# A change to a kernel

A Trainium2 kernel in raw Bass. Each change is traced through the code before it is run; then its result is given, and at the end why.

## The inputs

From the reference program:

~~~python
D_MODEL = 1024
BATCH = 1
SEQ = 256
DEPTH = 2
CHUNK = 64
N_MIXERS = 2
RMS_EPS = 1e-6
SWA_WINDOW = 128
SWA_CHUNKS = SWA_WINDOW // CHUNK
A_HEADS = 16
A_KV_HEADS = 4
A_GROUP = A_HEADS // A_KV_HEADS
A_HEAD_DIM = 64
A_Q_DIM = A_HEADS * A_HEAD_DIM
A_KV_DIM = A_KV_HEADS * A_HEAD_DIM
A_QKV_DIM = A_Q_DIM + 2 * A_KV_DIM
B_QK_HEADS = 8
B_V_HEADS = 16
B_HEAD_DIM = 128
B_QK_DIM = B_QK_HEADS * B_HEAD_DIM
B_V_DIM = B_V_HEADS * B_HEAD_DIM
B_CONV_DIM = 2 * B_QK_DIM + B_V_DIM
B_IN_DIM = B_CONV_DIM + B_V_DIM + 2 * B_V_HEADS
CONV_WIDTH = 4
D_FF_DENSE = 2816
N_EXPERTS = 8
TOP_K = 2
D_FF_EXPERT = 3584
kernel_name = 'hybrid_swa_sink_gdn_moe_trunk'
_drawn_inputs = setup_inputs
def setup_inputs(seed: int = 0) -> dict:
    key = jax.random.key(seed)
    ks = jax.random.split(key, 24)
    n_a = (DEPTH + 1) // 2
    n_b = DEPTH // 2
    f32 = jnp.float32
    def w(k, shape, fan_in):
        return jax.random.normal(k, shape, f32) * (fan_in ** -0.5)
    dt = jnp.exp(jax.random.uniform(ks[9], (n_b, B_V_HEADS), f32, np.log(1e-3), np.log(1e-1)))
    return {
        'x': jax.random.normal(ks[0], (BATCH, SEQ, D_MODEL), f32),
        'norm_g': 1.0 + 0.02 * jax.random.normal(ks[1], (DEPTH, 2, D_MODEL), f32),
        'final_norm_g': 1.0 + 0.02 * jax.random.normal(ks[2], (D_MODEL,), f32),
        'attn_w_qkv': w(ks[3], (n_a, D_MODEL, A_QKV_DIM), D_MODEL),
        'attn_b_qkv': 0.02 * jax.random.normal(ks[4], (n_a, A_QKV_DIM), f32),
        'attn_sinks': 0.5 * jax.random.normal(ks[5], (n_a, A_HEADS), f32),
        'attn_w_o': w(ks[6], (n_a, A_Q_DIM, D_MODEL), A_Q_DIM),
        'dn_w_in': w(ks[7], (n_b, D_MODEL, B_IN_DIM), D_MODEL),
        'dn_conv_w': w(ks[8], (n_b, CONV_WIDTH, B_CONV_DIM), CONV_WIDTH),
        'dn_a_log': jnp.log(jax.random.uniform(ks[10], (n_b, B_V_HEADS), f32, 1.0, 16.0)),
        'dn_dt_bias': dt + jnp.log(-jnp.expm1(-dt)),
        'dn_norm_g': 1.0 + 0.02 * jax.random.normal(ks[11], (n_b, B_HEAD_DIM), f32),
        'dn_w_o': w(ks[12], (n_b, B_V_DIM, D_MODEL), B_V_DIM),
        'ffn_w_gate': w(ks[13], (n_a, D_MODEL, D_FF_DENSE), D_MODEL),
        'ffn_w_up': w(ks[14], (n_a, D_MODEL, D_FF_DENSE), D_MODEL),
        'ffn_w_down': w(ks[15], (n_a, D_FF_DENSE, D_MODEL), D_FF_DENSE),
        'moe_w_router': w(ks[16], (n_b, D_MODEL, N_EXPERTS), D_MODEL),
        'moe_w_gate': w(ks[17], (n_b, N_EXPERTS, D_MODEL, D_FF_EXPERT), D_MODEL),
        'moe_w_up': w(ks[18], (n_b, N_EXPERTS, D_MODEL, D_FF_EXPERT), D_MODEL),
        'moe_w_down': w(ks[19], (n_b, N_EXPERTS, D_FF_EXPERT, D_MODEL), D_FF_EXPERT),
    }
def setup_inputs(seed=0):
    import zlib
    import numpy as np
    out = dict(_drawn_inputs(seed))
    spreads = {}
    factors = {}
    for name, (base, spread) in spreads.items():
        noise = np.random.default_rng([zlib.crc32(name.encode()), seed]).standard_normal(out[name].shape)
        drawn = base * np.exp(spread * noise) if base else spread * noise
        out[name] = jnp.asarray(drawn.astype(out[name].dtype))
    for name, factor in factors.items():
        out[name] = (out[name] * factor).astype(out[name].dtype)
    return out
~~~

## The kernel

This version passes the check below. Parts that the changes do not touch are left out, as marked.

~~~python
from contextlib import ExitStack
import numpy as np
import concourse.bass as bass
from concourse import mybir
ALU = mybir.AluOpType
ACT = mybir.ActivationFunctionType
F32 = mybir.dt.float32
F32R = mybir.dt.float32r
I32 = mybir.dt.int32
U32 = mybir.dt.uint32
AX_X = mybir.AxisListType.X
P = 128
SEQ = 256
TB = SEQ // P
D = 1024
# ... lines 16 to 32 left out
TILE, TILES = 32, 3
SLOTS = TILE * TILES
# ... lines 35 to 41 left out
def table():
# ... lines 43 to 52 left out
    parts["iota32"] = j % TILE + 0 * i
    parts["dump"] = np.where(j < TILES, 4 * (2 * SEQ + TILE * j + i % TILE), 0) + i // TILE
    at, out = 0, []
# ... lines 56 to 67 left out
def trunk(nc, x, norm_g, final_norm_g, w_qkv, b_qkv, sinks, w_o, w_in, conv_w, a_log, dt_bias, dn_norm_g,
          dn_w_o, f_gate, f_up, f_down, w_router, e_gate, e_up, e_down, tab, ali, out):
    sems = {}
    psum = nc.alloc_psum_tensor("banks", [P, 8 * 512], F32)
    bank = [psum[:, n * 512:(n + 1) * 512] for n in range(8)]
    products = psum[:, 0:TILES * 512].rearrange("p (t c) -> p t c", t=TILES)
    base = (nc.sbuf_base + 63) // 64 * 64
    KB = 1024
    def at(name, n, kb, dt=F32, parts=P):
# ... lines 77 to 83 left out
    X = at("X", TB * D, 112)[:, :].rearrange("p (b d) -> p b d", b=TB)
    tabs = at("tabs", 10 * P, 120)
    par = at("par", 964, 128)
    S = at("S", GH * BH, 131.875)[:, :].rearrange("p (h d) -> p h d", h=GH)
# ... lines 88 to 132 left out
    next_rows = at("next_rows", 2 * TILES, W0 + 30.25, I32)
    gather_rows = next_rows[:, TILES:2 * TILES]
    scatter_rows = at("scatter_rows", TILES, W0 + 30.3125, I32)
    dest = at("dest", TB * TURNS, W0 + 30.5)[:, :].rearrange("p (b e) -> p b e", b=TB)
    tilerow = at("tilerow", TB * TURNS * 2 * TILES, W0 + 30.75)[:, :].rearrange("p (b e t) -> p b e t", b=TB, t=2 * TILES)
# ... lines 138 to 142 left out
    xg = xg_rows[:, :].rearrange("p (t k s) -> p t k s", t=TILES, k=KT)
    ylast = at("ylast", TILES * 256, W0 + 26)
    yrow = at("yrow", TILES * 256, W0 + 33)
    zeros = at("zeros", D, W0 + 0)
    chosen = at("chosen", 2 * TB * D, W0 + 0)[:, :].rearrange("p (k b d) -> p k b d", k=2, b=TB)
    esil = at("esil", TILES * 512, W0 + 36)[:, :].rearrange("p (t c) -> p t c", t=TILES)
    ehid = at("ehid", TILES * 256, W0 + 57)
    ehT = [at(f"ehT{n}", TILES * 256, W0 + 60 + 3 * n) for n in range(2)]
    selr = at("selr", TB * TILES * P, W0 + 54)[:, :].rearrange("p (b t s) -> p b t s", b=TB, t=TILES)
    selTr = at("selTr", TB * TILES * P, W0 + 66)
    late = at("late", 2 * P, W0 + 70)
    iota32, dump = late[:, 0:P], late[:, P:P + 2 * TILES]
# ... lines 155 to 177 left out
    cmb = small(TB)
# ... lines 179 to 183 left out
    own, earlier = ranks[:, 0:3 * NE], ranks[:, 3 * NE:6 * NE]
# ... lines 185 to 192 left out
    with ExitStack() as ctx:
        def sem(name):
            if name not in sems:
                sems[name] = ctx.enter_context(nc.semaphore(name))
            return sems[name]
# ... lines 198 to 278 left out
        LAST_BANKS = (6, 7, 0, 1, 2, 3, 4, 5)
# ... lines 280 to 299 left out
        def _(sp):
            x_rows = x[0].rearrange("(b p) d -> p b d", p=P)
            sp.dma_start(ident, tab[:, 0:P]).then_inc(ident_loaded, 16)
            sp.dma_start(X[:, :, 0:D // 2], x_rows[:, :, 0:D // 2]).then_inc(x_loaded, 16)
            sp.dma_start(grow[:, :], norm_g.rearrange("l n (k p) -> (l n k) p", p=P)).then_inc(sem("rows_loaded"), 16)
            sp.dma_start(cwrow[:, :], conv_w[0].rearrange("w (t c) -> (w t) c", c=P)).then_inc(sem("rows_loaded"), 16)
            sp.dma_start(X[:, :, D // 2:], x_rows[:, :, D // 2:]).then_inc(x_late, 16)
# ... lines 307 to 394 left out
        def _(pool):
# ... lines 396 to 471 left out
            def body(it, last):
# ... lines 473 to 476 left out
                for t in range(TILES):
# ... lines 478 to 480 left out
                if not last:
# ... lines 482 to 484 left out
                    for t in range(TILES):
# ... lines 486 to 499 left out
        def _(act):
# ... lines 501 to 521 left out
            def sum_squares():
                for b in range(TB):
                    i = act.activation(squares[:, b, :], X[:, b, :], ACT.Square, accum_out=ms[:, b:b + 1])
# ... lines 525 to 640 left out
            for g in range(GROUPS):
# ... lines 642 to 680 left out
                for lv in range(1, LEVELS):
                    u = g * (LEVELS - 1) + lv - 1
                    if lv < LEVELS - 1:
                        for q in range(2):
                            act.wait_ge(*((sem("TT_ready"), 4 * (u - 1) + 2 * q + 2) if lv > 1 else (sem("TT0_ready"), 2 * g + 2)))
                            for b in range(TB):
                                n_ = slice(4 * b + 2 * q, 4 * b + 2 * q + 2)
# ... lines 688 to 693 left out
                    if more and lv == 1:
                        projected(g + 1, 1)
                    ahead(2 + lv)
                act.wait_ge(sem("wT_psum"), g + 1)
                for b in range(TB):
                    i = act.copy(wT[:, 4 * b:4 * b + 4, :], four(4 + b))
                i.then_inc(sem("wT_ready"), 1)
                for b in range(TB):
                    act.wait_ge(sem("v_psum"), g * TB + b + 1)
                    act.copy(vnew, bank[2].rearrange("p (h d) -> p h d", h=GH)).then_inc(sem("v_ready"), 1)
                    act.wait_ge(sem("o_psum"), g * TB + b + 1)
                    for h in range(GH):
                        i = act.activation(osq[:, h * P:(h + 1) * P], bank[b][:, h * P:(h + 1) * P], ACT.Square,
                                           accum_out=ss8[:, 4 * b + h:4 * b + h + 1])
                    i.then_inc(sem("sq_ready"), 1)
                    if b == 0:
                        ahead(9)
            outputs_hi(GROUPS - 1)
            hi_panels.upto(P_MOE - 1)
            for j in range(4):
                act.wait_ge(sem("hT_psum"), 13 + j)
                act.copy(hTf[:, 2 * j:2 * j + 2, :], bank[j].rearrange("p (k t) -> p k t", k=2)).then_inc(sem("hTf_ready"), 1)
            for b in range(TB):
                act.wait_ge(sem("h2_ready"), b + 1)
                act.copy(h2hi[:, b, :], H3[:, b, :]).then_inc(sem("h2hi_ready"), 1)
            def silu(used, wide_):
                n_ = 512 if wide_ else 256
                act.wait_ge(panel_used, used)
                act.activation(esil[64:P, :, 0:n_], products[0:64, :, 0:n_], ACT.Silu).then_inc(sem("esil_ready"), 1)
            def picked_rows(done):
                for h in range(2):
                    act.wait_ge(sem("pick_psum"), done + (h + 1))
                    act.copy(picked[:, h * 512:(h + 1) * 512], bank[6 + h]).then_inc(sem("picked_ready"), 1)
            def gathered_sb():
                for h in range(2):
                    act.wait_ge(sem("gath_psum"), h + 1)
                    rows_ = bank[6 + h].rearrange("p (k s) -> p k s", k=4)[:, :, 0:SLOTS]
                    act.copy(xg[:, :, 4 * h:4 * h + 4, :].rearrange("p t k i -> p k t i"),
                             rows_.rearrange("p k (t i) -> p k t i", t=TILES)).then_inc(sem("xg_ready"), 1)
            def output_row(used, dst, name):
                act.wait_ge(panel_used, used)
                act.copy(dst[:, 0:512], bank[4])
                act.copy(dst[:, 512:768], bank[5][:, 0:256]).then_inc(sem(name), 1)
            def body(it, last):
                def used(i):
                    return it * EP + (B_MOE + i)
                output_row(used(0), yrow, "yrow_ready")
                silu(used(G1 + 8), True)
                if last:
                    act.wait_ge(sem("selT_psum"), 1)
                    act.copy(selTr[:, 0:512], bank[6])
                    act.copy(selTr[:, 512:768], bank[7][:, 0:256]).then_inc(sem("selT_ready"), 1)
                silu(used(G2 + 8), True)
                silu(used(G3 + 4), False)
                if last:
                    return
                silu(used(GN + 8), True)
            act.wait_ge(sem("route_dve"), 1)
            act.activation(e2[:, 0:2], e2[:, 0:2], ACT.Exp).then_inc(sem("route_act"), 1)
            picked_rows(0)
            gathered_sb()
            silu(P_MOE + 8, True)
            act.wait_ge(sem("npass_ready"), 1)
            final = last_turn(act)
            with act.Fori(0, final) as it:
# ... lines 759 to 765 stand in the diff
            chain = [0]
            def link(i):
                chain[0] += 1
                i.then_inc(sem("dve_chain"), 1)
                dve.wait_ge(sem("dve_chain"), chain[0])
            def lo(n, v):
                if v == 0:
                    h_ = slice(0, PANEL // 2)
                    dve.wait_ge(sem("first_half_hi"), 1)
                    dve.tensor_tensor(wlo[:, h_], raw[:, h_], whi[:, h_].bitcast(F32), ALU.subtract)\
                        .then_inc(sem("first_half_lo"), 1)
                    h_ = slice(PANEL // 2, PANEL)
                    dve.wait_ge(hi_ready, 1)
                    dve.tensor_tensor(wlo[:, h_], raw[:, h_], whi[:, h_].bitcast(F32), ALU.subtract).then_inc(lo_ready, 1)
                    return
                dve.wait_ge(hi_ready, v + 1)
                dve.tensor_tensor(slot(wlo, n, SPLIT), slot(raw, n, RAW), slot(whi, n, SPLIT).bitcast(F32),
                                  ALU.subtract).then_inc(lo_ready, 1)
            lo_panels = Split(lo)
            def split_lo(norm):
                for j in range(4):
                    dve.wait_ge(sem("xhi_ready"), 4 * norm + j + 1)
                    for k in range(2 * j, 2 * j + 2):
                        s_ = slice(k * SEQ, (k + 1) * SEQ)
                        i = dve.scalar_tensor_tensor(out=xlo[:, s_], in0=bank[j][:, k % 2 * SEQ:(k % 2 + 1) * SEQ],
                                                     scalar=gcol[:, norm * KT + k:norm * KT + k + 1],
                                                     in1=xhi[:, s_].bitcast(F32), op0=ALU.mult, op1=ALU.subtract)
                    i.then_inc(sem("xlo_ready"), 1)
            def add_y(used, nth):
                for h in range(2):
                    dve.wait_ge(*((panel_used, used) if h else (sem("half_rows"), nth)))
                    for b in range(TB):
                        s_ = X[:, b, h * 512:(h + 1) * 512]
                        i = dve.tensor_tensor(s_, s_, bank[4 + 2 * b + h], ALU.add)
                    i.then_inc(sem("x_ready"), 1)
            dve.memset(spare[:, :].bitcast(F32), 0.0).then_inc(sem("spare_ready"), 1)
            dve.memset(sa[:, 0:1], 0.0).then_inc(sem("warm_ready"), 1)
            dve.memset(kT[:, :, 0:CHUNK], 0.0)
            dve.memset(vsh[0:HD, 0, :], 0.0).then_inc(sem("pads_ready"), 1)
            dve.wait_ge(sem("rows_psum"), 1)
            dve.tensor_copy(convw, bank[4][:, 4 * KT:4 * KT + P])
            dve.tensor_copy(gcol, bank[4][:, 0:4 * KT]).then_inc(sem("gcol_ready"), 1)
            dve.wait_ge(sem("gcol_ready"), 1)
            split_lo(0)
            for c in range(3):
                lo_panels.upto(min(2 * c + 3, P_WO))
                dve.wait_ge(panel_used, 2 * c + 2)
                dve.wait_ge(sem("rs_ready"), 1)
                dve.wait_ge(bias_loaded, 48)
                for b in range(TB):
                    s_ = slice(QKV_COLS[c], QKV_COLS[c] + 512)
                    i = dve.scalar_tensor_tensor(out=qkv[:, b, s_], in0=bank[4 + 2 * (c % 2) + b],
                                                 scalar=rs[:, b:b + 1], in1=bqkv[:, s_], op0=ALU.mult, op1=ALU.add)
                i.then_inc(sem("qkv_ready"), 1)
            for f in (7, 9):
                dve.wait_ge(sem("head_psum"), f + 1)
                dve.tensor_copy(head_dst(f), head_src(f)).then_inc(sem("head_sb_late"), 1)
            dve.wait_ge(bias_loaded, 48)
            sk2 = sink16.rearrange("p (j r) -> p r j", r=2)
            for r in range(2):
                i = dve.tensor_copy(sink8[r * HD:(r + 1) * HD, :], sk2[r * HD:(r + 1) * HD, r, :])
            link(i)
            def largest(n):
                dve.wait_ge(sem("score_psum"), n + 1)
                for h in range(2):
# ... lines 831 to 874 left out
            for c in range(FCH + 1):
                if c < FCH:
# ... lines 877 to 879 left out
                    for b in range(TB):
                        s_ = slice(b * 256, b * 256 + 256)
# ... lines 882 to 930 left out
            def outputs_lo(g):
                for f in range(2):
                    dve.wait_ge(sem("onhi_ready"), 2 * g + f + 1)
                    s_ = slice(f * 512, (f + 1) * 512)
                    dve.tensor_tensor(onlo[:, s_], bank[f], onhi[:, s_].bitcast(F32), ALU.subtract).then_inc(sem("onlo_ready"), 1)
            def add_outputs(g, h, first_bank):
                dve.wait_ge(panel_used, WO[g, h] + 1)
                for b in range(TB):
                    s_ = X[:, b, h * 512:(h + 1) * 512]
# ... lines 940 to 954 left out
            for g in range(GROUPS):
# ... lines 956 to 988 left out
                def shared(b, m):
                    kk = bank[2 + b].rearrange("p (k m f) -> p k m f", k=2, m=2)[:, :, m, :]
                    return kk.unsqueeze(2).broadcast_to([P, 2, 2, P])
                def by_pairs(t, b):
                    return t[:, 4 * b:4 * b + 4, :].rearrange("p (k r) f -> p k r f", r=2)
                for b in range(TB):
                    i = dve.tensor_tensor(by_pairs(A, b), shared(b, 1), by_pairs(EB, b), ALU.mult)
                i.then_inc(sem("A_ready"), 1)
                dve.wait_ge(sem("A_ready"), g + 1)
                level0 = tb_("level0").unsqueeze(1).broadcast_to([P, GH, P])
                eye = ident.unsqueeze(1).broadcast_to([P, GH, P])
                for b in range(TB):
                    dve.tensor_tensor(T[:, 4 * b:4 * b + 4, :], A[:, 4 * b:4 * b + 4, :], level0, ALU.mult)\
                        .then_inc(sem("T0_ready"), 1)
                dve.wait_ge(sem("masked"), g + 1)
                for b in range(TB):
                    i = dve.tensor_tensor(by_pairs(attnT, b), shared(b, 0), by_pairs(E, b), ALU.mult)
                i.then_inc(sem("attn_ready"), 1)
                dve.wait_ge(sem("attn_ready"), g + 1)
                for b in range(TB):
                    dve.wait_ge(sem("TT0_psum"), 2 * g + b + 1)
                    dve.tensor_tensor(TT[:, 4 * b:4 * b + 4, :], eye, bank[b].rearrange("p (n f) -> p n f", n=4), ALU.subtract)\
                        .then_inc(sem("TT0_ready"), 1)
                ahead(2)
                for lv in range(1, LEVELS):
                    u = g * (LEVELS - 1) + lv - 1
                    for q in range(2):
                        dve.wait_ge(sem("P_psum"), 2 * u + q + 1)
                        p_ = bank[2 + q][:, 0:128].rearrange("p (h f) -> p h f", h=2)
                        if lv < LEVELS - 1:
                            same = tb_(f"level{lv}")[:, 0:64].unsqueeze(1).broadcast_to([P, 2, 64])
                            i = dve.tensor_tensor(Pc[:, 2 * q:2 * q + 2, :], p_, same, ALU.mult)
                        else:
                            i = dve.tensor_copy(Pc[:, 2 * q:2 * q + 2, :], p_)
                        i.then_inc(sem("P_ready"), 1)
                    if lv == 1:
                        dve.wait_ge(sem("TT0_ready"), 2 * g + 2)
                    for q in range(2):
                        dve.wait_ge(sem("dTT_psum"), 2 * u + q + 1)
                        for b in range(TB):
                            d_ = of_blocks(bank[2 + 2 * b + q][:, 0:128].rearrange("p (h f) -> p h f", h=2), lv, None)
                            t_ = of_blocks(TT[:, 4 * b + 2 * q:4 * b + 2 * q + 2, :], lv, 1)
                            dve.tensor_tensor(t_, t_, d_, ALU.subtract).then_inc(sem("TT_ready"), 1)
                    if g and lv == 3:
                        add_outputs(g - 1, 1, lambda b, h: 6 + b).then_inc(sem("outputs_added"), 1)
                    ahead(2 + lv)
                for b in range(TB):
                    if b == 0:
                        dve.wait_ge(sem("s_psum"), g + 1)
                        dve.tensor_copy(S, bank[3].rearrange("p (h d) -> p h d", h=GH)).then_inc(sem("S_ready"), 1)
                    elif g + 1 < GROUPS:
                        z_scaled(g + 1)
                    dve.wait_ge(sem("rs_ready"), 3 + 3 * g + 2 + b)
                    o3 = otmp[b][:, :].rearrange("p (h d) -> p h d", h=GH)
                    link(dve.tensor_tensor(o3, bank[b].rearrange("p (h d) -> p h d", h=GH),
                                           r8[:, 4 * b:4 * b + 4].unsqueeze(2).broadcast_to([P, GH, BH]), ALU.mult))
                    z_ = group_part(g)[:, b, :]
                    dve.wait_ge(sem("zg_ready"), g + 1)
                    dve.tensor_tensor(z_, z_, otmp[b][:, :], ALU.mult).then_inc(sem("o_done"), 1)
                    if b == 0:
                        ahead(9)
            outputs_lo(GROUPS - 1)
            lo_panels.upto(P_MOE - 1)
            for h in range(2):
                add_outputs(GROUPS - 1, h, lambda b, h: 4 + 2 * b + h).then_inc(sem("x_ready"), 1)
            dve.wait_ge(sem("x_ready"), 6)
            for b in range(TB):
                i = dve.tensor_tensor_reduce(H3[:, b, :], X[:, b, :], X[:, b, :], 1.0, 0.0, ALU.mult, ALU.add, ms[:, b:b + 1])
            i.then_inc(sem("ms_ready"), 1)
            for h in range(2):
                i = dve.memset(bank[4 + h], 0.0)
            i.then_inc(sem("zeroed"), 1)
            dve.wait_ge(gain_loaded, 16)
            dve.wait_ge(sem("rs_ready"), 4 + 3 * GROUPS)
            for b in range(TB):
                dve.scalar_tensor_tensor(out=H3[:, b, :], in0=X[:, b, :], scalar=rs[:, b:b + 1], in1=gain3[:, :],
                                         op0=ALU.mult, op1=ALU.mult).then_inc(sem("h2_ready"), 1)
            def h2_low(b):
                dve.wait_ge(sem("h2hi_ready"), b + 1)
                dve.tensor_tensor(h2lo[:, b, :], H3[:, b, :], h2hi[:, b, :].bitcast(F32), ALU.subtract).then_inc(sem("h2lo_ready"), 1)
            def hidden(u, even, wide_, earlier_=True):
                k_, n_ = (8, 512) if wide_ else (4, 256)
                by_row = lambda t, s: t[64:P, :, s * n_ // 2:(s + 1) * n_ // 2].rearrange("p t (j k) -> p t k j", k=k_)
                eT = ehT[0 if even else 1]
                dve.wait_ge(sem("esil_ready"), u + 1)
                if earlier_:
                    dve.wait_ge(sem("ehT_ready"), u)
                for s in range(2):
                    i = dve.tensor_tensor(ehid[64 * s:64 * s + 64, 0:TILES * n_ // 2].rearrange("p (t k j) -> p t k j", t=TILES, k=k_),
                                          by_row(products, s), by_row(esil, s), ALU.mult)
                i.then_inc(sem("ehid_ready"), 1)
                dve.wait_ge(sem("ehid_ready"), u + 1)
                dve.transpose(eT[:, 0:TILES * n_ // 2], ehid[:, 0:TILES * n_ // 2]).then_inc(sem("ehT_ready"), 1)
            def select(turn):
                for b in range(TB):
                    i = dve.tensor_scalar(sel[:, b, :], tb_("iota"), pos[:, b, bass.ds(turn, 1)], None, ALU.is_equal)
                return i
            def select32(turn):
                for b in range(TB):
                    i = dve.tensor_scalar(sel32[:, b, :], iota32, pos32[:, b, bass.ds(turn, 1)], None, ALU.is_equal)
                return i
            def select_last(turn):
                for b in range(TB):
                    for t in range(TILES):
                        i = dve.tensor_scalar(selr[:, b, t, :], iota32, float(TILE * t), pos[:, b, bass.ds(turn, 1)],
                                              ALU.add, ALU.is_equal)
                i.then_inc(sem("selr_ready"), 1)
            def add_chosen():
                dve.wait_ge(sem("chosen_loaded"), 16)
                for k in range(2):
                    for b in range(TB):
                        i = dve.scalar_tensor_tensor(out=X[:, b, :], in0=chosen[:, k, b, :], scalar=gt[:, 2 * k + b:2 * k + b + 1],
                                                     in1=X[:, b, :], op0=ALU.mult, op1=ALU.add)
                    link(i)
            def body(it, last):
                if last:
                    select_last(it)
                hidden(it * ECH + 1, False, True)
                if not last:
                    dve.wait_ge(sem("numbers_read"), it + 1)
                    select32(it + 1).then_inc(sem("sel_ready"), 1)
                hidden(it * ECH + 2, True, True)
                if not last:
                    dve.wait_ge(sem("y_stored"), it * 48 + 112)
                    dve.tensor_copy(scatter_rows[:, :], next_rows[:, 0:TILES]).then_inc(sem("scatter_rows_ready"), 1)
                    dve.wait_ge(sem("scatter_rows_ready"), it + 2)
                    next_turn_rows(it + 1, it + 2).then_inc(sem("numbers_read"), 1)
                hidden(it * ECH + 3, False, False)
                if not last:
                    dve.wait_ge(sem("rows_gathered"), it * 16 * TILES + 16 * TILES + 16)
                    for t in range(TILES):
                        i = dve.transpose(xg[:, t, :, :], picked[:, t * 256:(t + 1) * 256].rearrange("p (j k) -> p k j", k=KT))
                    i.then_inc(sem("xg_ready"), 2)
                if last:
                    add_chosen()
                    return
                hidden(it * ECH + 4, True, True)
            def next_turn_rows(turn, count):
                dve.wait_ge(sem("numbers_psum"), count)
                e_ = bank[6][:, 0:TURNS * 2 * TILES].rearrange("p (e t) -> p e t", t=2 * TILES)[:, bass.ds(turn, 1), :]
                return dve.scalar_tensor_tensor(out=next_rows[:, :].unsqueeze(1), in0=e_, scalar=4.0, in1=dump.unsqueeze(1),
# ... lines 1130 to 1154 left out
            h2_low(0)
            dve.wait_ge(sem("gates_psum"), 5)
            by_block = lambda t: t.rearrange("p (b e) -> p b e", b=TB)
            dve.tensor_reduce(cnt, bank[0][:, 2 * NE:3 * NE], AX_X, ALU.max)
            link(dve.tensor_tensor(pos[:, :, 0:NE], by_block(bank[0][:, 0:TB * NE]), by_block(msk), ALU.mult))
            link(dve.tensor_scalar(pos[:, :, 0:NE], pos[:, :, 0:NE], -1.0, None, ALU.add))
            select(0).then_inc(sem("sel_ready"), 1)
            h2_low(1)
            for p in range(1, PASSES):
                dve.tensor_scalar(pos[:, :, p * NE:(p + 1) * NE], pos[:, :, 0:NE], -float(p * SLOTS), None, ALU.add)
            dve.tensor_scalar(pos[:, :, TURNS:], pos[:, :, 0:1], -float(PASSES * SLOTS), None, ALU.add)
            dve.tensor_scalar(tmp8[:, 0:1], cnt, 2.0 * SLOTS + 0.5, 1.0, ALU.is_gt, ALU.mult)
            link(dve.tensor_scalar(cnt, cnt, float(SLOTS) + 0.5, 1.0, ALU.is_gt, ALU.mult))
            link(dve.tensor_tensor(cnt, cnt, tmp8[:, 0:1], ALU.add))
            link(dve.tensor_copy(npass[:, :], cnt))
            dve.tensor_copy(cnt, cnt).then_inc(sem("npass_ready"), 1)
            dve.wait_ge(sem("late_loaded"), 16)
            dve.tensor_scalar(over1, pos, TILE - 0.5, 1.0, ALU.is_gt, ALU.mult)
            link(dve.tensor_scalar(over2, pos, 2 * TILE - 0.5, 1.0, ALU.is_gt, ALU.mult))
            link(dve.scalar_tensor_tensor(out=pos32, in0=over1, scalar=-float(TILE), in1=pos, op0=ALU.mult, op1=ALU.add))
            link(dve.scalar_tensor_tensor(out=pos32, in0=over2, scalar=-float(TILE), in1=pos32, op0=ALU.mult, op1=ALU.add))
            select32(0)
            link(dve.tensor_reduce(rowcol[:, 2:3], tb_("tri"), AX_X, ALU.add))
            for b in range(TB):
                i = dve.tensor_scalar(rowcol[:, b:b + 1], rowcol[:, 2:3], -1.0, 128.0 + b * P, ALU.mult, ALU.add)
            link(i)
            for b in range(TB):
                i = dve.tensor_scalar(dest[:, b, 0:NE], oh2[:, b * NE:(b + 1) * NE], float(SEQ), rowcol[:, b:b + 1], ALU.mult, ALU.add)
            link(i)
            for p in range(1, PASSES):
                i = dve.tensor_copy(dest[:, :, p * NE:(p + 1) * NE], dest[:, :, 0:NE])
            link(i)
            link(dve.scalar_tensor_tensor(out=dest, in0=dest, scalar=-2.0 * SEQ, in1=pos[:, :, 0:TURNS],
                                          op0=ALU.add, op1=ALU.subtract))
            lists = ((0, dest), (TILES, rowcol[:, 0:TB].unsqueeze(2).broadcast_to([P, TB, TURNS])))
            for t, rows_ in lists:
                dve.tensor_tensor(tilerow[:, :, :, t + 1], rows_, over1[:, :, 0:TURNS], ALU.mult)
                i = dve.tensor_tensor(tilerow[:, :, :, t + 2], rows_, over2[:, :, 0:TURNS], ALU.mult)
            link(i)
            for t, rows_ in lists:
                i = dve.tensor_tensor(tilerow[:, :, :, t], rows_, tilerow[:, :, :, t + 1], ALU.subtract)
            link(i)
            for t, rows_ in lists:
                i = dve.tensor_tensor(tilerow[:, :, :, t + 1], tilerow[:, :, :, t + 1], tilerow[:, :, :, t + 2], ALU.subtract)
            link(i)
            link(dve.tensor_copy(scatter_rows[:, :], dump[:, 0:TILES]))
            dve.tensor_copy(rowcol[:, 2:3], rowcol[:, 2:3]).then_inc(sem("scatter_rows_ready"), 1)
            dve.wait_ge(sem("route_act"), 1)
            link(dve.tensor_scalar(gt[:, 0:2], e2[:, 0:2], 1.0, None, ALU.add))
            link(dve.reciprocal(gt[:, 0:2], gt[:, 0:2]))
            link(dve.tensor_tensor(gt[:, 2:4], gt[:, 0:2], e2[:, 0:2], ALU.mult))
            for b in range(TB):
                e_ = slice(b * NE + NE - 1, b * NE + NE)
                i = dve.tensor_scalar(cmb[:, b:b + 1], oh1[:, e_], gt[:, b:b + 1], None, ALU.mult)
            link(i)
            for b in range(TB):
                e_ = slice(b * NE + NE - 1, b * NE + NE)
                i = dve.scalar_tensor_tensor(out=cmb[:, b:b + 1], in0=oh2[:, e_], scalar=gt[:, 2 + b:3 + b], in1=cmb[:, b:b + 1],
                                             op0=ALU.mult, op1=ALU.add)
            link(i)
            next_turn_rows(0, 1).then_inc(sem("numbers_read"), 1)
            hidden(0, True, True, False)
            dve.wait_ge(sem("npass_ready"), 1)
            final = last_turn(dve)
            with dve.Fori(0, final) as it:
# ... lines 1220 to 1231 stand in the diff
            dve.wait_ge(gain_loaded, 32)
            dve.wait_ge(sem("rs_ready"), 5 + 3 * GROUPS)
            for b in range(TB):
                dve.scalar_tensor_tensor(out=H3[:, b, :], in0=X[:, b, :], scalar=rs[:, b:b + 1], in1=gain3[:, :],
                                         op0=ALU.mult, op1=ALU.mult).then_inc(sem("h_ready"), 1)
        @block.tensor
        def _(pe):
            def triple(ps, lhs_hi, lhs_lo, n, cols, start, stop):
                wh, wl = slot(whi, n, SPLIT)[:, cols], slot(wlo, n, SPLIT)[:, cols]
                pe.matmul(ps, lhs_hi, wh, start=start, stop=False)
                pe.matmul(ps, lhs_hi, wl, start=False, stop=False)
                return pe.matmul(ps, lhs_lo, wh, start=False, stop=stop)
            def xT(k, b):
                s_ = slice(k * SEQ + b * P, k * SEQ + (b + 1) * P)
                return xhi[:, s_], xlo[:, s_]
            def use(n):
                pe.wait_ge(lo_ready, n + 1)
            def first_panel(outs):
                for k0 in (0, 2):
                    pe.wait_ge(*((lo_ready, 1) if k0 else (sem("first_half_lo"), 1)))
                    pe.wait_ge(sem("xlo_ready"), k0 // 2 + 1)
                    for b in range(TB):
                        for k in (k0, k0 + 1):
                            i = triple(outs[b], *xT(k, b), 0, slice(k * 512, (k + 1) * 512), k == 0, False)
                i.then_inc(panel_used, 1)
                return 1
            def wide_panel(n, half, outs):
                if n == 0:
                    return first_panel(outs)
                use(n)
                for b in range(TB):
                    for k in range(4):
                        kt = half * 4 + k
                        if n < 2 and b == 0 and k % 2 == 0:
                            pe.wait_ge(sem("xlo_ready"), kt // 2 + 1)
                        i = triple(outs[b], *xT(kt, b), n, slice(k * 512, (k + 1) * 512), kt == 0, kt == KT - 1)
                i.then_inc(panel_used, 1)
                return n + 1
            def narrow_panel(n, outs, norm=None):
                use(n)
                for b in range(TB):
                    for k in range(KT):
                        if norm is not None and b == 0 and k % 2 == 0:
                            pe.wait_ge(sem("xlo_ready"), 4 * norm + k // 2 + 1)
                        i = triple(outs[b], *xT(k, b), n, slice(k * 256, (k + 1) * 256), k == 0, k == KT - 1)
                i.then_inc(panel_used, 1)
                return n + 1
            def row_half(n, b, lhs, first, last):
                use(n)
                for k in range(2):
                    for h in range(2):
                        i = triple(bank[4 + 2 * b + h], *lhs(k, b), n, slice(k * 1024 + h * 512, k * 1024 + (h + 1) * 512),
                                   first and k == 0, last and k == 1)
                return i
            def last_rows(n, lhs):
                use(n)
                for h in range(2):
                    for b in range(TB):
                        for k in range(2):
                            i = triple(bank[4 + 2 * b + h], *lhs(k, b), n, slice(k * 1024 + h * 512, k * 1024 + (h + 1) * 512),
                                       False, k == 1)
                    i.then_inc(panel_used if h else sem("half_rows"), 1)
                return n + 1
            def row_panel(n, lhs, first, last):
                for b in range(TB):
# ... lines 1297 to 1320 left out
            transposed(X, 0)
# ... lines 1322 to 1396 left out
            transposed(X, 1)
            def hT(k, b):
                s_ = slice(k * SEQ + b * P, k * SEQ + (b + 1) * P)
# ... lines 1400 to 1414 left out
            transposed(X, 2)
            def beta_decay():
# ... lines 1417 to 1419 left out
                for k in range(KT):
                    s_, x_ = slice(k * 2 * VH, (k + 1) * 2 * VH), slice(k * SEQ, (k + 1) * SEQ)
# ... lines 1422 to 1437 left out
            def project(g, i):
# ... lines 1439 to 1449 left out
                if m < 2:
                    for k in range(KT):
                        if g == 0 and i == 0 and k % 2 == 0:
                            pe.wait_ge(sem("xlo_ready"), 8 + k // 2 + 1)
                        i_ = triple(bank[6 + b][:, m * 256:(m + 1) * 256], *xT(k, b), nn, slice(k * 256, (k + 1) * 256),
                                    k == 0, k == KT - 1)
                else:
                    for k in range(4):
                        kt = m % 2 * 4 + k
                        i_ = triple(bank[6 + b], *xT(kt, b), nn, slice(k * 512, (k + 1) * 512), kt == 0, kt == KT - 1)
                if b == 1:
                    i_.then_inc(panel_used, 1)
            def output(g, i, o_):
# ... lines 1463 to 1466 left out
                for k in range(4):
                    s_ = slice(k * SEQ + b * P, k * SEQ + (b + 1) * P)
                    i_ = triple(o_, onhi[:, s_], onlo[:, s_], nn, slice(k * 512, (k + 1) * 512), k == 0, k == 3)
# ... lines 1470 to 1503 left out
            for g in range(GROUPS):
# ... lines 1505 to 1578 left out
                for lv in range(1, LEVELS):
# ... lines 1580 to 1601 left out
                    for q in range(2):
                        pe.wait_ge(sem("P_ready"), 2 * u + q + 1)
                        pe.wait_ge(sem("T_ready"), 2 * u + q + 1)
                        for h in (2 * q, 2 * q + 1):
                            for b in range(TB):
                                k_ = slice(64 * b, 64 * b + 64)
# ... lines 1608 to 1645 left out
            transposed(X, 3)
# ... lines 1647 to 1660 left out
            def token_tile(first, t, q, width):
                at_ = t * width
                return bank[first + at_ // 512][TILE * q:TILE * (q + 1), at_ % 512:at_ % 512 + width]
            def gate_up(n0, done, first, end, wide_=True):
                k_, n_ = (2, 512) if wide_ else (4, 256)
                for i in range(first // 2, end // 2):
# ... lines 1667 to 1670 left out
                    for k in range(k_):
                        kt = k_ * i + k
                        for t in range(TILES):
                            for q in range(4):
                                last = pe.matmul(bank[t][TILE * q:TILE * (q + 1), 0:n_].rearrange("p (s c) -> p s c", s=2),
# ... lines 1676 to 1678 left out
            def down(n0, done, u, even, m0, m1, wide_, first, last):
                pe.wait_ge(sem("ehT_ready"), u + 1)
                eT = ehT[0 if even else 1]
                for m in range(m0, m1):
                    n = n0 + m
                    pe.wait_ge(*expert_landed(n, done))
                    w = expert_slot(n)
                    for k in range(2):
                        for t in range(TILES):
                            h_ = (t * (8 if wide_ else 4) + 2 * m + k) * TILE
                            for q in range(4):
                                at_ = k * 1024 + q * 256
                                i = pe.matmul(token_tile(4, t, q, 256), eT[:, h_:h_ + TILE], w[:, at_:at_ + 256],
                                              start=first and m == 0 and k == 0 and t % 2 == 0, stop=last and m == m1 - 1 and k == 1, skip_group_check=t % 2 == 1)
                    i.then_inc(panel_used, 1)
            def hidden_done(u):
                pe.wait_ge(sem("ehid_ready"), u + 1)
            def row_numbers():
                for b in range(TB):
                    i = pe.matmul(bank[6][:, 0:TURNS * 2 * TILES], sel32[:, b, :], tilerow[:, b, :, :].rearrange("p e t -> p (e t)"),
                                  start=b == 0, stop=b == TB - 1)
                i.then_inc(sem("numbers_psum"), 1)
            def pick(tokens):
                pe.wait_ge(sem("sel_ready"), tokens + 1)
                for h in range(2):
                    s_ = slice(h * 512, (h + 1) * 512)
                    for b in range(TB):
                        pe.matmul(bank[6 + h], sel[:, b, :], h2hi[:, b, s_], start=b == 0, stop=False)
                        i = pe.matmul(bank[6 + h], sel[:, b, :], h2lo[:, b, s_], start=False, stop=b == TB - 1)
                    i.then_inc(sem("pick_psum"), 1)
            def gather():
                by_block = picked[:, :].rearrange("p (r k) -> p k r", k=KT)
                for h in range(2):
                    pe.wait_ge(sem("picked_ready"), 2)
                    for k in range(4):
                        i = pe.transpose(bank[6 + h][:, k * P:(k + 1) * P], by_block[:, 4 * h + k], ident)
                    i.then_inc(sem("gath_psum"), 1)
            def body(it, last):
                hidden_done(it * ECH)
                gate_up(B_MOE + G1, it, 0, 8)
                pe.wait_ge(sem("yrow_ready"), it + 1)
                down(B_MOE + D0, it, it * ECH, True, 0, 3, True, True, False)
                if last:
                    pe.wait_ge(sem("selr_ready"), 1)
                    for t in range(TILES):
                        for b in range(TB):
                            k = t * TB + b
                            i = pe.transpose(bank[6 + k // 4][:, k % 4 * P:(k % 4 + 1) * P], selr[:, b, t, :], ident)
                    i.then_inc(sem("selT_psum"), 1)
                down(B_MOE + D0, it, it * ECH, True, 3, 4, True, False, False)
                if last:
                    pe.wait_ge(sem("selT_ready"), 1)
                hidden_done(it * ECH + 1)
                gate_up(B_MOE + G2, it, 0, 8)
                pe.wait_ge(sem("ehT_ready"), it * ECH + 2)
                if not last:
                    pe.wait_ge(sem("sel_ready"), it + 2)
                    row_numbers()
                down(B_MOE + D1, it, it * ECH + 1, False, 0, 4, True, False, False)
                if not last:
                    pe.wait_ge(sem("numbers_read"), it + 2)
                hidden_done(it * ECH + 2)
                gate_up(B_MOE + G3, it, 0, 4, False)
                down(B_MOE + D2, it, it * ECH + 2, True, 0, 4, True, False, False)
                if not last:
                    pe.wait_ge(sem("xg_ready"), it * 2 + 4)
                hidden_done(it * ECH + 3)
                if not last:
                    gate_up(B_MOE + GN, it, 0, 8)
                down(B_MOE + (D3_LAST if last else D3), it, it * ECH + 3, False, 0, 2, False, False, True)
            pe.wait_ge(sem("zeroed"), 1)
            pick(0)
            keep_clock(4, bank[1])
            gather()
            keep_clock(6, bank[1])
            pe.wait_ge(sem("xg_ready"), 2)
            gate_up(P_MOE, 0, 0, 4)
            pe.wait_ge(sem("scatter_rows_ready"), 1)
            row_numbers()
            gate_up(P_MOE, 0, 4, 8)
            pe.wait_ge(sem("numbers_read"), 1)
            pe.wait_ge(sem("npass_ready"), 1)
            final = last_turn(pe)
            for it in range(NE - 2):
                body(it, False)
            with pe.Fori(NE - 2, final) as it:
                body(it, False)
# ... lines 1766 to 1777 stand in the diff
_SINGLE = ["attn_w_qkv", "attn_w_o", "dn_w_in", "dn_w_o", "ffn_w_gate", "ffn_w_up", "ffn_w_down",
           "moe_w_gate", "moe_w_up", "moe_w_down"]
def kernel(**inputs):
    import concourse.bacc as _bacc
    from concourse.bass_utils import run_bass_kernel_spmd as _run
    nc = _bacc.Bacc("TRN2", target_bir_lowering=False, num_devices=1)
    arrays, args = {}, []
    def given(name, a):
        arrays[name] = a
        return nc.dram_tensor(name, a.shape, mybir.dt.from_np(a.dtype), kind="ExternalInput").ap()
    for name in _INS:
        a = given(f"in_{name}_dram", np.ascontiguousarray(inputs[name]))
        args.append(a[0] if name in _SINGLE else a)
    args.append(given("table_dram", table()))
    args.append(given("alibi_dram", alibi()))
    args.append(nc.dram_tensor("out_0_dram", (1, SEQ, D), F32, kind="ExternalOutput").ap())
    trunk(nc, *args)
    r = _run(nc, [arrays], core_ids=[0])
    return r.results[0]["out_0_dram"]
~~~

## The check

Each version is built for the chip and then run in the instruction-level simulator with its race detector on. The run must end, and the outputs must be finite and agree with the reference within bounds. A version can fail by a data race, a semaphore race, a deadlock, NaN or inf, wrong values, a read of memory that it has not written, or a refusal by the build. The simulator fills memory that was never written with NaN and refuses most reads of bytes that still belong to an earlier tile. The race detector takes semaphore waits and drains, with what follows from them, as order. Queue order serves between TensorE's matmuls and transposes, except in the row-tile case below; on another engine it does not order a compute instruction's write after an earlier compute instruction's read, whatever the distance. It also counts as data races, when nothing orders them, two engines on one PSUM bank and 32-partition quadrant, reads included; two matmuls from different row tiles of one tiling mode into one bank and quadrant; and two Pool instructions in which different Q7 cores both read or both write the same 16 partitions, the cores being counted from each operand's start partition. A wait on an engine's compute instruction covers its earlier compute instructions. Most reads of SBUF or PSUM bytes last written under another tensor's name are refused, padding included.

## Change 1, to the kernel above

~~~diff
--- before.py
+++ after.py
@@ -759,7 +759,7 @@
                 body(it, False)
             body(final, True)
             output_row(final * EP + (P_MOE + EP), ylast, "ylast_ready")
-            act.wait_ge(sem("last_added"), 4)
+            act.wait_ge(sem("last_added"), 2)
             act.activation(squares[:, 0, :], X[:, 0, :], ACT.Square, accum_out=ms[:, 0:1]).then_inc(sem("last_square_ready"), 1)
         @block.vector
         def _(dve):
@@ -1220,12 +1220,12 @@
                 body(it, False)
             body(final, True)
             for b in range(TB):
-                for q in range(4):
-                    dve.wait_ge(sem("last_comb_psum"), 4 * b + q + 1)
-                    s_ = X[:, b, q * 256:(q + 1) * 256]
-                    dve.scalar_tensor_tensor(out=s_, in0=bank[LAST_BANKS[4 * b + q]][:, 0:256], scalar=cmb[:, b:b + 1], in1=s_,
+                dve.wait_ge(sem("last_comb_psum"), b + 1)
+                for h in range(2):
+                    s_ = X[:, b, h * 512:(h + 1) * 512]
+                    dve.scalar_tensor_tensor(out=s_, in0=bank[LAST_BANKS[2 * b + h]], scalar=cmb[:, b:b + 1], in1=s_,
                                              op0=ALU.mult, op1=ALU.add).then_inc(sem("last_added"), 1)
-            dve.wait_ge(sem("last_added"), 8)
+            dve.wait_ge(sem("last_added"), 4)
             link(dve.tensor_tensor_reduce(H3[:, 1, :], X[:, 1, :], X[:, 1, :], 1.0, 0.0, ALU.mult, ALU.add, ms[:, 1:2]))
             dve.wait_ge(sem("last_square_ready"), 1)
             dve.tensor_copy(ms[:, 1:2], ms[:, 1:2]).then_inc(sem("ms_ready"), 1)
@@ -1766,12 +1766,13 @@
             body(final, True)
             pe.wait_ge(sem("ylast_ready"), 1)
             for b in range(TB):
-                for q in range(4):
-                    p_ = slice(TILE * q, TILE * (q + 1))
-                    for t in range(TILES):
-                        i = pe.matmul(bank[LAST_BANKS[4 * b + q]][:, 0:256], selTr[p_, (t * TB + b) * P:(t * TB + b + 1) * P],
-                                      ylast[p_, t * 256:(t + 1) * 256], start=t == 0, stop=t == TILES - 1)
-                    i.then_inc(sem("last_comb_psum"), 1)
+                for t in range(TILES):
+                    for q in range(4):
+                        p_ = slice(TILE * q, TILE * (q + 1))
+                        i = pe.matmul(bank[LAST_BANKS[2 * b + q // 2]][:, q % 2 * 256:(q % 2 + 1) * 256],
+                                      selTr[p_, (t * TB + b) * P:(t * TB + b + 1) * P], ylast[p_, t * 256:(t + 1) * 256],
+                                      start=t == 0 and q % 2 == 0, stop=t == TILES - 1, skip_group_check=q % 2 == 1)
+                i.then_inc(sem("last_comb_psum"), 1)
 _INS = ["x", "norm_g", "final_norm_g", "attn_w_qkv", "attn_b_qkv", "attn_sinks", "attn_w_o", "dn_w_in", "dn_conv_w",
         "dn_a_log", "dn_dt_bias", "dn_norm_g", "dn_w_o", "ffn_w_gate", "ffn_w_up", "ffn_w_down", "moe_w_router",
         "moe_w_gate", "moe_w_up", "moe_w_down"]
~~~

### Trace

1. The diff, hunk by hunk.
   - ScalarE: `act.wait_ge(sem("last_added"), 4)` becomes 2, ahead of the `Square` over `X[:, 0, :]`.
   - VectorE: eight adds of 256 columns from `bank[LAST_BANKS[4 * b + q]]` become four adds of 512 columns from `bank[LAST_BANKS[2 * b + h]]`. The wait on `last_comb_psum` becomes `b + 1`, and the closing wait on `last_added` goes from 8 to 4.
   - TensorE: the loop nest turns from b, q, t to b, t, q. The destination becomes `bank[LAST_BANKS[2 * b + q // 2]]`, columns `q % 2 * 256` onward. `start` is limited to even q, `skip_group_check` is added for odd q, and one increment of `last_comb_psum` is made per b.

2. ScalarE wait. Does 2 cover all of `X[:, 0, :]`? The increments of `last_added` come from the VectorE adds, one each, in the order (b=0,h=0), (b=0,h=1), (b=1,h=0), (b=1,h=1). Value 2 follows the two adds that write columns 0:512 and 512:1024 of block 0. The later adds write `X[:, 1, :]`, which is disjoint from what the `Square` reads. The wait covers exactly its data.

3. VectorE counts. `last_comb_psum` now rises once per b, to 1 and then 2, and the waits are 1 and 2. `last_added` reaches 4 and the wait is 4, before `tensor_tensor_reduce` reads `X[:, 1, :]`. Nothing waits for a value that is never reached, and each semaphore has one incrementing engine, so neither a deadlock nor a semaphore race appears here.

4. VectorE operands. `bank[...]` is [128, 512] fp32, one whole 2 KiB bank. `s_` is [128, 512] in SBUF, and `cmb[:, b:b + 1]` is a [P, 1] scalar. There is one PSUM tensor input, so the operands are legal. Which columns arrive? Row group q of `ylast` supplies output columns q*256 to q*256+255, as the removed lines placed them with `s_ = X[:, b, q * 256:(q + 1) * 256]`. In the new form q=0 and q=1 fill columns 0:256 and 256:512 of the first bank, giving h=0, and q=2 and q=3 fill the second, giving h=1. The mapping agrees.

5. Banks and earlier readers. `LAST_BANKS = (6, 7, 0, 1, 2, 3, 4, 5)`, so b=0 uses 6 and 7, and b=1 uses 0 and 1.
   - Banks 6 and 7 last held the `selr` transposes. ScalarE copies them out and raises `selT_ready`, on which TensorE waits in `body(final, True)`.
   - Banks 0 and 1 last held `products` of the G3 panel. Its readers are `silu(used(G3 + 4), False)` and `hidden(it * ECH + 3, ...)`. The final `down(..., it * ECH + 3, ...)` opens with `pe.wait_ge(sem("ehT_ready"), u + 1)`, and that increment follows `hidden`'s reads, themselves after `esil_ready`.
   - `ylast_ready` orders the new matmuls behind the ScalarE reads of banks 4 and 5.
   
   Reuse against other engines closes.

6. Accumulation bits. For b=0, t=0 the issue order is q=0 into bank 6 columns 0:256 with `start=True`, q=1 into bank 6 columns 256:512 with `start=False`, then q=2 and q=3 likewise in bank 7. Does q=1 add onto stale transposes? The Trainium skill's page on PSUM says that a first matmul clears the bits of the whole 2 KiB bank over the quadrants it writes. The output spans 128 partitions, so all four quadrants are cleared, and q=1 overwrites provided that it lands after the clear. At t=1 and t=2 all `start` flags are false and each half accumulates on its own columns. Taken in issue order, the sums are right. That conclusion depends on the order between q=0 and q=1.

7. Is that order given? The operands are `selTr[p_, ...]` and `ylast[p_, ...]` with `p_ = slice(TILE * q, TILE * (q + 1))`: 32 partitions starting at 0, 32, 64 and 96. The row tile follows from where the operands start, so q=0 is row tile 0, q=1 is row tile 32, q=2 is 64 and q=3 is 96. All have 32 rows and a 128-column output, hence one tiling mode.
   - First trips, b=0, t=0: row tile 0 writes bank 6, quadrants 0 to 3. The very next instruction, from row tile 32, writes bank 6, quadrants 0 to 3. Then tiles 64 and 96 both write bank 7.
   - Middle, t=1: tile 0 writes bank 6 again, after tile 32's write to it at t=0, with only q=2 and q=3 issued between.
   - Last, b=1, t=2: tiles 0 and 32 write bank 0, tiles 64 and 96 write bank 1.

8. Do disjoint columns save it? The Trainium skill's page on PSUM states that two TensorE writes from different row tiles of one tiling mode into one bank and quadrant raise the collision. The same page makes the guarded unit bank by quadrant, not the address. The columns 0:256 and 256:512 lie in the same 2 KiB bank of the same partitions, so disjoint columns do not help.

9. Does any wait stand between them? The loop body contains only `pe.matmul`, and the sole increment comes after both inner loops. The only wait is `pe.wait_ge(sem("ylast_ready"), 1)`, ahead of all of them. Queue order between TensorE instructions does not serve across row tiles of one tiling mode in one bank and quadrant under the check. The suspicion is therefore followed to a failure.

10. The removed form for comparison. There, each q had its own bank (6, 7, 0, 1 for b=0; 2, 3, 4, 5 for b=1), so any one bank received three matmuls of a single row tile. Eight banks for eight (b, q) pairs kept row tiles apart. Packing two q per bank removes that separation.

11. Build side. The outputs are 256 columns inside one bank, the odd half carries `skip_group_check`, and the operand shapes are those of the removed code. No printed rule refuses them.

12. Weighing. Counts, column mapping, bank reuse and flags close. The first defect met is the second matmul of the new loop, row tile 32 into bank 6 beside row tile 0, on every schedule, since nothing can come between. The forecast is a data race reported as a PSUM bank conflict inside TensorE.

Verdict before the run: it fails with a data race (chance of passing: 4 in 100).

### Result

The version failed with a data race.

~~~text
PsumBankConflict: PSUM bank conflict (core 0): PE WRITE(banks) and the earlier PE WRITE(banks) both use PSUM bank 6, partitions 0-31, and nothing orders them: the earlier instruction is PE instruction #9716 and engine PE is only synchronized with PE instructions through #9715. PSUM collision: two Tensor Engine matmuls from different row tiles (stationary operands at SBUF partitions 0 and 32, tiling mode 32x128) write the same PSUM bank quadrant (partitions 0-127 and 0-127) without ordering. The PE array runs different row tiles of one tiling mode concurrently; on trn2 this is NRT error 1004 (PSUM_COLLISION) at 4 or more fp32 columns per matmul and silently wrong sums at 1-2 columns.
Prior Instruction I-14128 :  PE Matmult wait:S[ylast_ready]>=1 out=[dt.float32@banks_set+3072:[[4096, 128], [1, 256]]] in=[dt.float32@ylast_133_set:[[768, 32], [1, 256]], dt.float32@selTr_142_set:[[768, 32], [1, 128]]] start_tensor_calc=True stop_tensor_calc=False tile_size=(32, 128) tile_position=(0, 0) 
Current Instruction I-14129 :  PE Matmult out=[dt.float32@banks_set+3328:[[4096, 128], [1, 256]]] in=[dt.float32@ylast_133_set+24576:[[768, 32], [1, 256]], dt.float32@selTr_142_set+24576:[[768, 32], [1, 128]]] start_tensor_calc=False stop_tensor_calc=False tile_size=(32, 128) tile_position=(32, 0) 
~~~

## Trying a fix

Steps 7 to 9 found it: PE #9715 and #9716 (I-14128, I-14129) are q=0 and q=1 at b=0, t=0, row tiles 0 and 32 in bank 6. The two column halves need a TensorE completion wait between them; one serves all banks.

~~~diff
--- before.py
+++ after.py
@@ -1221,5 +1221,5 @@
             body(final, True)
             for b in range(TB):
-                dve.wait_ge(sem("last_comb_psum"), b + 1)
+                dve.wait_ge(sem("last_comb_psum"), b + 2)
                 for h in range(2):
                     s_ = X[:, b, h * 512:(h + 1) * 512]
@@ -1766,12 +1766,16 @@
             body(final, True)
             pe.wait_ge(sem("ylast_ready"), 1)
-            for b in range(TB):
-                for t in range(TILES):
-                    for q in range(4):
-                        p_ = slice(TILE * q, TILE * (q + 1))
-                        i = pe.matmul(bank[LAST_BANKS[2 * b + q // 2]][:, q % 2 * 256:(q % 2 + 1) * 256],
-                                      selTr[p_, (t * TB + b) * P:(t * TB + b + 1) * P], ylast[p_, t * 256:(t + 1) * 256],
-                                      start=t == 0 and q % 2 == 0, stop=t == TILES - 1, skip_group_check=q % 2 == 1)
-                i.then_inc(sem("last_comb_psum"), 1)
+            for odd in range(2):
+                if odd:
+                    pe.wait_ge(sem("last_comb_psum"), 1)
+                for b in range(TB):
+                    for t in range(TILES):
+                        for q in (odd, odd + 2):
+                            p_ = slice(TILE * q, TILE * (q + 1))
+                            i = pe.matmul(bank[LAST_BANKS[2 * b + q // 2]][:, q % 2 * 256:(q % 2 + 1) * 256],
+                                          selTr[p_, (t * TB + b) * P:(t * TB + b + 1) * P], ylast[p_, t * 256:(t + 1) * 256],
+                                          start=t == 0 and q % 2 == 0, stop=t == TILES - 1, skip_group_check=q % 2 == 1)
+                    if odd or b == TB - 1:
+                        i.then_inc(sem("last_comb_psum"), 1)
 _INS = ["x", "norm_g", "final_norm_g", "attn_w_qkv", "attn_b_qkv", "attn_sinks", "attn_w_o", "dn_w_in", "dn_conv_w",
         "dn_a_log", "dn_dt_bias", "dn_norm_g", "dn_w_o", "ffn_w_gate", "ffn_w_up", "ffn_w_down", "moe_w_router",
~~~

Each bank takes three matmuls of one row tile, then, after the wait for 1, three of the other. The wait covers every even-q matmul, and the odd halves find bits cleared by the even start. The counts are the new risk: last_comb_psum reaches 1, 2, 3, and VectorE waits for 2 and 3, after both halves of a block. The 512-column adds and four banks stay. Bits, group checks and counts close, so a pass is likely. Chance of passing: 92 in 100.

The patched version passed the check.

The run confirms the patched lines as a set; the patched version was not run on a chip. It cures the fault: even row tiles complete before odd ones start. It gives up overlap between them, and block 0's odd matmuls now wait for block 1's even ones as well. Block 0's odd matmuls are still issued before block 1's odd matmuls. The cause's "PE #9715 and #9716 (I-14128, I-14129)" is wrong: the message calls the earlier instruction #9716, and #9715 is the last one synchronized.

## Why change 1 failed

The rule that decides is in the message and on the Trainium skill's PSUM page: different row tiles of one tiling mode may not write one bank and quadrant unordered. Before the change, `LAST_BANKS[4 * b + q]` gave each row tile its own bank. The fault is real on trn2: the page measured error 1004 at 4 or more fp32 columns, and these matmuls write 256. This version was not run on a chip here.

The trace in hindsight. The forecast was right. Step 7 decided it, by working out the row tile from each operand's start partition; step 8 ruled out the disjoint columns and step 9 found no wait between the matmuls. The first result settles step 11: the build accepted the version, since the simulator reached the two matmuls. Step 6's flag reasoning was not exercised there, because the conflict came at the second matmul. The patched version keeps those flags, issues the odd halves after the wait and passed, which supports it.

To carry over. When a change packs several matmuls into one PSUM bank, derive each one's row tile from the start partition of its SBUF operands; two different row tiles of one tiling mode that write one bank and quadrant need an ordering wait or an explicit drain between them, or separate banks, even on disjoint columns.
